# A change to a kernel

A Trainium2 kernel in raw Bass. Each change is traced through the code before it is run; then its result is given, and at the end why.

## The inputs

From the reference program:

~~~python
D_MODEL = 1024
BATCH = 1
SEQ = 256
DEPTH = 2
RMS_EPS = 1e-6
ROPE_THETA = 500000.0
Q_BLOCK = 128
A_HEADS = 8
A_KV_HEADS = 2
A_HEAD_DIM = 64
A_ROT = A_HEAD_DIM // 4
IDX_HEADS = 8
IDX_DIM = 32
IDX_ROT = IDX_DIM // 4
IDX_TOPK_MAX = 256
SC_W = 512
SC_KERNEL = 3
GM_W = 512
GM_GROUPS = 4
GM_GROUP_W = GM_W // GM_GROUPS
GM_CHUNK = 128
M_DINNER = 512
M_HEAD_DIM = 64
M_HEADS = M_DINNER // M_HEAD_DIM
M_GROUPS = 2
M_STATE = 64
M_CONV = 4
M_CHUNK = 128
M_BC = M_GROUPS * M_STATE
M_XBC = M_DINNER + 2 * M_BC
N_BRANCH = 4
BRANCH_W = 512
N_EXPERTS = 16
N_EXPERT_GROUPS = 4
EXPERTS_PER_GROUP = N_EXPERTS // N_EXPERT_GROUPS
TOP_K = 2
D_FF_EXPERT = 512
A_Q = A_HEADS * A_HEAD_DIM
A_KV = A_KV_HEADS * A_HEAD_DIM
IDX_Q = IDX_HEADS * IDX_DIM
IN_SPLITS = (A_Q, A_KV, A_KV, IDX_Q, IDX_DIM, IDX_HEADS,
             SC_W, SC_W, SC_W,
             2 * GM_W,
             M_DINNER, M_XBC, M_HEADS,
             N_BRANCH * D_MODEL)
IN_COLS = sum(IN_SPLITS)
~~~

The reference program's inputs, by name, type and shape:

~~~text
x: float32 [1, 256, 1024]
c: float32 [1, 1024]
positions: int32 [1, 256]
ada_w: float32 [2, 1024, 6144]
ada_b: float32 [2, 6144]
norm1_g: float32 [2, 1024]
w_in: float32 [2, 1024, 9008]
q_norm_g: float32 [2, 64]
k_norm_g: float32 [2, 64]
sc_conv_w: float32 [2, 3, 512]
g_v_norm_g: float32 [2, 512]
g_spatial_w: float32 [2, 4, 128, 128]
g_spatial_b: float32 [2, 4, 128]
m_conv_w: float32 [2, 4, 768]
m_conv_b: float32 [2, 768]
m_dt_bias: float32 [2, 8]
m_a_log: float32 [2, 8]
m_d: float32 [2, 8]
m_norm_g: float32 [2, 512]
w_branch: float32 [2, 4, 512, 1024]
w_out: float32 [2, 1024, 1024]
norm2_g: float32 [2, 1024]
router_w: float32 [1024, 16]
router_bias: float32 [16]
exp_w_gate: float32 [2, 16, 1024, 512]
exp_w_up: float32 [2, 16, 1024, 512]
exp_w_down: float32 [2, 16, 512, 1024]
~~~

## The kernel

This version passes the check below. Parts that the changes do not touch are left out, as marked.

~~~python
import math
from contextlib import ExitStack
import numpy as np
import concourse.bass as bass
from concourse import mybir
F32 = mybir.dt.float32
F32R = mybir.dt.float32r
I32 = mybir.dt.int32
ALU = mybir.AluOpType
ACT = mybir.ActivationFunctionType
AX_X = mybir.AxisListType.X
P = 128
D_MODEL, SEQ, DEPTH = 1024, 256, 2
TT = SEQ // P
KD = D_MODEL // P
W = 512
HK = KD // 2
# ... lines 18 to 24 left out
NE, EG, EPG, FF = 16, 4, 4, 512
# ... lines 26 to 31 left out
PR = {}
# ... lines 33 to 88 left out
PROJ_JOBS = ["C", "B", "A", "xbc", "gv", "z", "gu", "scc", "scx", "scb"]
PROJ_JOBS += [f"g{i}{j}" for i in BRANCH_ORDER for j in range(2)] + ["o0", "o1"]
S_JOBS = ["h1_0", "h1_1", "qiT", "kiT"]
# ... lines 92 to 96 left out
V_JOBS = ["h1_2", "h1_3", "wsT"]
# ... lines 98 to 110 left out
BY_UNIT = {f"b{i}{j}1": UNITS.index((f"b{i}{j}", 0)) for i in BRANCH_ORDER for j in range(2)}
BY_CHUNK = {"gate10": 0, "gate11": 1, "mod67": 3, "mod89": 5}
V_PLAIN = [n for n in V_JOBS if n not in BY_UNIT and n not in BY_CHUNK and n != "pad"]
NVR = len(V_PLAIN)
NPJ, NSJ, NVJ = len(PROJ_JOBS), len(S_JOBS), len(V_JOBS)
# ... lines 116 to 122 left out
def hybrid_trunk(nc, x, c, positions, ada_w, ada_b, norm1_g, w_in, q_norm_g, k_norm_g, sc_conv_w,
# ... lines 124 to 127 left out
    with ctx:
# ... lines 129 to 134 left out
        def sem(name):
            return ctx.enter_context(nc.semaphore(name))
        bank = ctx.enter_context(nc.psum_tensor("bank", [P, 8, W], F32))
# ... lines 138 to 140 left out
        hT = sb("hT", [KD, SEQ])
        scratch = sb("scratch", [TT * D_MODEL])
        merged = scratch[:, :].rearrange("p (t d) -> p t d", t=TT)
# ... lines 144 to 166 left out
        modc = sb("modc", [2, 2, KD])
# ... lines 168 to 218 left out
        rt1 = sb("rt1", [7, TT, NE])
# ... lines 220 to 239 left out
        h2_high = part_of("oT_gv", "h2_high", 0, [KD, SEQ])
# ... lines 241 to 246 left out
        xn_high = part_of("P_sb", "xn_high", 0, [TT, D_MODEL])
        xn_low = part_of("scratch", "xn_low", 0, [TT, D_MODEL])
# ... lines 249 to 271 left out
        s_ready, s_evac = sem("s_ready"), sem("s_evac")
        v_ready, v_evac = sem("v_ready"), sem("v_evac")
# ... lines 274 to 279 left out
        xn_ready, modc_ready = sem("xn_ready"), sem("modc_ready")
# ... lines 281 to 297 left out
        xn_rounded, xn_split, rows_rounded, rows_ready = (
            sem("xn_rounded"), sem("xn_split"), sem("rows_rounded"), sem("rows_ready"))
# ... lines 300 to 302 left out
        dense_gated, dense_added, pads = sem("dense_gated"), sem("dense_added"), sem("pads")
        columns_in = sem("columns_in")
        first_half_in, piece_rounded, piece_split = sem("first_half_in"), sem("piece_rounded"), sem("piece_split")
# ... lines 306 to 312 stand in the diff
        scoresT_in, scoresT_ready = sem("scoresT_in"), sem("scoresT_ready")
        o_rounded, o_split = sem("o_rounded"), sem("o_split")
        h_rounded, h_split = sem("h_rounded"), sem("h_split")
# ... lines 316 to 325 left out
        def columns_of(n):
            return slice(0, SMALL if UNITS[n][0] == "B" else W)
        def ps(name):
            if name in S_JOBS:
                return bank[:, 6 + S_JOBS.index(name) % 2, :]
            return bank[:, 4 + V_JOBS.index(name) % 2, :]
# ... lines 332 to 336 left out
        def _(sp):
# ... lines 338 to 358 left out
            for l in range(DEPTH):
# ... lines 360 to 363 left out
                for n, (name, h) in enumerate(UNITS):
                    s = n % RING
                    ks = slice(HK * h, HK * h + HK)
# ... lines 367 to 422 left out
        def _(pool):
# ... lines 424 to 449 left out
            for f in range(EG):
                pool.memset(order[:, 0, f:f + 1], float(f)).then_inc(consts, 1)
                pool.memset(order[:, 1, f:f + 1], float(EG - 1 - f)).then_inc(consts, 1)
# ... lines 453 to 487 left out
        def _(pe):
# ... lines 489 to 498 left out
            for l in range(DEPTH):
# ... lines 500 to 577 left out
                def busy(n):
                    for _ in range(n):
                        mm(bank[:, 2, 0:SEQ], ident[:, :], future[:, :], start=True, stop=True)
# ... lines 581 to 689 left out
                mm(b[:, 16:32], ones[:, :], da, start=True, stop=True).then_inc(v_ready, 1)
                chan_project(b_scx, split_unit(), 1, 0, range(CT), h_early).then_inc(units_read, 1)
                pe.wait_ge(p_ready, l + 1)
                for i in range(4):
# ... lines 694 to 706 left out
                    pe.wait_ge(s_evac, l * NSJ + S_JOBS.index(f"PT{i}b") + 1 + 2)
# ... lines 708 to 714 left out
                def cumulative(ch):
                    pe.wait_ge(R_ready, l * 2 + ch + 1)
                    for hh in range(2):
                        b = begin("v", f"ab{ch}{hh}")
                        mm(b[:, :], ones[:, :], scratch[:, ch * 1024 + hh * W:ch * 1024 + hh * W + W],
                           start=True, stop=True).then_inc(v_ready, 1)
                def chunk_output(ch):
# ... lines 722 to 726 left out
                    last.then_inc(v_ready, 1)
# ... lines 728 to 744 left out
                pe.wait_ge(s_evac, l * NSJ + S_JOBS.index("states") + 1 + 2)
                mm(b[:, :], xbcT[:, 5, P:2 * P], prevd[:, :], start=True, stop=True).then_inc(v_ready, 1)
# ... lines 747 to 750 left out
                for q in range(2):
# ... lines 752 to 757 left out
                    last.then_inc(v_ready, 1)
# ... lines 759 to 768 left out
                for n, (i, j) in enumerate(GATE_STEPS):
# ... lines 770 to 790 left out
                    for t in range(TT):
# ... lines 792 to 796 left out
                        last.then_inc(units_read if t else v_ready, 1)
# ... lines 798 to 801 left out
                for j in range(2):
                    b = begin("proj", f"o{j}")
                    o_out.append([b[:, t, :] for t in range(TT)])
                    if j == 0:
                        pe.wait_ge(s_evac, l * NSJ + S_JOBS.index("mT1") + 1 + 2)
# ... lines 807 to 810 left out
                pe.wait_ge(s_evac, l * NSJ + S_JOBS.index("mT3") + 1 + 2)
# ... lines 812 to 815 left out
                def turn_normed(t):
                    pe.wait_ge(xn_ready, l * 6 + 4 + 2 * t)
                    for kind, q, k0 in (("s", t, 0), ("v", 2 + t, HK)):
                        b = begin(kind, f"h2_{q}")
                        for k in range(HK):
                            last = tr(b[:, k * P:k * P + P], merged[:, t, (k0 + k) * P:(k0 + k + 1) * P], ident[:, :])
                        last.then_inc(s_ready if kind == "s" else v_ready, 1)
                tok_project(o_out[1], w1, 1, 0, W, h_late, tiles=(1,), ks=range(0, 2))
                turn_normed(0)
                tok_project(o_out[1], w1, 1, 0, W, h_late, tiles=(1,), ks=range(2, HK)).then_inc(units_read, 1)
                busy(7)
                turn_normed(1)
                def h_moe(kk):
                    return h2_high[:, kk, :], h_low[:, kk, :]
                b = begin("v", "router")
                pe.wait_ge(rw_split, 2)
                for t in range(TT):
                    ts = slice(t * P, t * P + P)
                    if t == 1:
                        busy(2)
                    for k in range(KD):
                        if k % HK == 0:
                            pe.wait_ge(h2_split, l * 3 + (1 if t == 0 else 2 + k // HK))
                        mm(b[0:2 * NE, ts], rw_parts[:, k, :], h2_high[:, k, ts], start=k == 0, stop=False,
                           skip_group_check=True)
                        last = mm(b[0:NE, ts], rw_parts[:, k, 0:NE], h_low[:, k, ts], start=False, stop=k == KD - 1,
                                  skip_group_check=True)
                last.then_inc(scoresT_in, 1)
                busy(1)
                pe.wait_ge(scoresT_ready, l + 1)
                for t in range(TT):
                    last = mm(b[:, SEQ + t * NE:SEQ + t * NE + NE], scoresT[:, t * P:t * P + P], fold[0:2 * NE, :],
# ... lines 848 to 854 stand in the diff
                mm(b[:, 0:EG], ones[:, :], g1, start=False, stop=True, skip_group_check=True).then_inc(v_ready, 1)
                b = begin("v", "place")
                mm(b[:, 0:2 * EG].rearrange("p (t g) -> p t g", t=TT), tri[:, :], rt1[:, 5, :, 0:EG], start=True,
                   stop=False, skip_group_check=True)
# ... lines 859 to 865 stand in the diff
                        last = mm(b[:, 0:ROWS], part[:, t, k * P:k * P + P], pick[:, t, :], start=n == 0, stop=n == 3,
                                  skip_group_check=True)
                    last.then_inc(v_ready if k % 2 else s_ready, 1)
                def backs():
# ... lines 870 to 874 left out
                    last.then_inc(v_ready, 1)
# ... lines 876 to 885 left out
                    last.then_inc(v_ready, 1)
# ... lines 887 to 956 left out
                for e in range(NE):
# ... lines 958 to 994 left out
                    if e == 1:
                        pe.wait_ge(s_evac, (l + 1) * NSJ + 2)
                        pe.wait_ge(v_evac, (l + 1) * NVJ + 2)
# ... lines 998 to 1007 left out
        def _(act):
# ... lines 1009 to 1014 left out
            for l in range(DEPTH):
                seen = {"s": 0, "proj": 0}
                def round_expert_unit(n):
# ... lines 1018 to 1025 left out
                    A(w_high[high_at(n)][:, :, :], ring[:, n % RING, :, :], ACT.Copy).then_inc(w_rounded, 1)
                def round_first_units():
                    act.wait_ge(units_read, l * UNITS_L + MOE0 + RING)
                    act.wait_ge(first_half_in, (l + 1) * 16)
                    high = w_high[high_at(0)]
                    for k in range(HK):
                        if k == 2:
# ... lines 1033 to 1038 stand in the diff
                    A(high[:, 2:, :], ring[:, 1, 2:, :], ACT.Copy).then_inc(w_rounded, 1)
                def round_mixer(n, layer=l):
                    cols = columns_of(n)
# ... lines 1042 to 1044 left out
                    A(mixer_high[n][:, :, cols], ring[:, n % RING, :, cols], ACT.Copy).then_inc(w_rounded, 1)
                def round_after(name):
                    round_mixer(ROUND_AFTER[name])
                def round_branch(i):
                    A(o_high[:, :, :], oT[:, i, :, :], ACT.Copy).then_inc(o_rounded, 1)
                def job(kind, name):
                    if name in ROUND_BEFORE:
                        round_mixer(ROUND_BEFORE[name])
                    jobs = S_JOBS if kind == "s" else PROJ_JOBS
                    assert jobs[seen[kind]] == name, (name, jobs[seen[kind]])
                    seen[kind] += 1
                    if kind == "s":
                        act.wait_ge(s_ready, l * NSJ + seen[kind])
                    else:
                        act.wait_ge(units_read, l * UNITS_L + UNITS.index((name, 1)) + 1 + RING)
                    return ps(name) if kind == "s" else pj(name)
# ... lines 1061 to 1067 left out
                def root(norm, t, mean_in, mean_count):
# ... lines 1069 to 1071 left out
                    A(st[:, 2, t:t + 1], st[:, 0, TT + t:TT + t + 1], ACT.Sqrt, scale=1.0 / D_MODEL,
                      bias=st[:, 1, t:t + 1]).then_inc(rs_ready, 1)
                def first_statistics():
# ... lines 1075 to 1084 left out
                    A(merged[:, 0, :], x_sb[:, 0, :], ACT.Copy, scale=st[:, 2, 2:3]).then_inc(xn_ready, 1)
                def second_square(t, j):
                    act.wait_ge(x_half, l * 4 + 2 * t + j + 1)
                    half = slice(j * W, j * W + W)
                    A(merged[:, t, half], x_sb[:, t, half], ACT.Square, accum_out=st[:, 0, TT * j + t:TT * j + t + 1]
                      ).then_inc(sq_ready if j else half_squared, 1)
                def second_norm(t):
                    root(2, t, half_mean, l * TT + t + 1)
                    act.wait_ge(rstd_ready, (2 * l + 1) * TT + t + 1)
                    A(merged[:, t, W:], x_sb[:, t, W:], ACT.Copy, scale=st[:, 2, 2 + t:3 + t]).then_inc(xn_ready, 1)
                def first_modulate():
                    act.wait_ge(modc_ready, l * 2 + 1)
                    for q in range(2):
                        b = job("s", f"h1_{q}")
                        for k in range(2):
                            kk = 2 * q + k
# ... lines 1101 to 1106 stand in the diff
                    for k in range(HK):
# ... lines 1108 to 1113 stand in the diff
                if l == 0:
                    round_mixer(0)
                first_modulate()
                act.wait_ge(s_evac, l * NSJ + S_JOBS.index("h1_1") + 1 + 2)
                A(h_high[:, 0:HK, :], hT[:, 0:HK, :], ACT.Copy).then_inc(h_rounded, 1)
                act.wait_ge(v_evac, l * NVJ + V_JOBS.index("h1_3") + 1 + 2)
                A(h_high[:, HK:, :], hT[:, HK:, :], ACT.Copy).then_inc(h_rounded, 1)
# ... lines 1121 to 1141 left out
                A(st[:, 4, 0:16], st[:, 3, 0:16], ACT.Exp, scale=-1.0).then_inc(dt_exp, 1)
# ... lines 1143 to 1149 left out
                copy(qiT[:, :, :], b[:, :].rearrange("p (g s) -> p g s", g=2)).then_inc(s_evac, 1)
# ... lines 1151 to 1153 left out
                last.then_inc(s_evac, 1)
# ... lines 1155 to 1158 left out
                def relu(t, g):
                    ns = (t + 1) * P
                    for u in range(2):
# ... lines 1162 to 1165 left out
                        A(scratch[:, (n % 2) * W:(n % 2) * W + 2 * ns], b[:, 0:2 * ns], ACT.Relu).then_inc(s_evac, 1)
# ... lines 1167 to 1174 left out
                for half in range(2):
                    b = job("s", f"qT{half}")
                    copy(qT[:, 2 * half:2 * half + 2, :], b[:, :].rearrange("p (i s) -> p i s", i=2)
                         ).then_inc(s_evac, 1)
# ... lines 1179 to 1182 left out
                last.then_inc(s_evac, 1)
                act.wait_ge(proj_evac, l * NPJ + PROJ_JOBS.index("gv") + 1 + 2)
# ... lines 1185 to 1190 left out
                if l == 0:
                    act.wait_ge(rw_in, 32)
                    A(rw_parts[:, :, 0:NE], rw[:, :, :], ACT.Copy).then_inc(rw_rounded, 1)
# ... lines 1194 to 1199 left out
                def exponentials(t):
                    act.wait_ge(max_ready, l * 2 + t + 1)
                    lo, hi = (0, P) if t == 0 else (P, 3 * P)
                    for hd in range(AH):
                        last = A(P_sb[:, hd, lo:hi], P_sb[:, hd, lo:hi], ACT.Exp, scale=AD ** -0.5,
                                 bias=st[:, 14 + t, hd:hd + 1], accum_out=st[:, 16 + t, hd:hd + 1])
# ... lines 1206 to 1217 left out
                for t in range(TT):
                    b = job("s", f"xs{t}")
                    copy(xs_tok[:, t, :], b[:, :]).then_inc(s_evac, 1)
                b = job("s", "Bt")
                copy(Btok[:, :], b[:, 0:P]).then_inc(s_evac, 1)
                exponentials(1)
                round_mixer(GATE0 - 2)
                act.wait_ge(units_read, l * UNITS_L + UNITS.index(("scx", 1)) + 1 + RING)
                copy(cx[:, :, 2:], pj("scx").rearrange("p b (m s) -> p (b m) s", m=2)).then_inc(cx_in, 1)
                for i in range(4):
                    for u in range(2):
                        hd = i + 4 * u
                        b = job("s", f"PT{i}{'ab'[u]}")
                        copy(PT[:, hd * 3 * P:(hd + 1) * 3 * P], b[:, 0:3 * P]).then_inc(s_evac, 1)
# ... lines 1232 to 1236 left out
                    last.then_inc(s_evac, 1)
# ... lines 1238 to 1241 left out
                copy(scT[:, :, :, :], b[:, :].rearrange("p (c g s) -> p c g s", c=2, g=2)).then_inc(s_evac, 1)
# ... lines 1243 to 1252 left out
                copy(prevd[64:128, 256:512], b[64:128, 256:512]).then_inc(s_evac, 1)
# ... lines 1254 to 1258 left out
                act.wait_ge(v_ready, l * NVR + V_PLAIN.index("yoff") + 1)
                round_mixer(GATE0 + 2)
                act.wait_ge(v_ready, l * NVR + V_PLAIN.index("y1") + 1)
# ... lines 1262 to 1272 left out
                for n, (i, j) in enumerate(GATE_STEPS):
                    u = GATE0 + 3 * n
                    if i == 3 and j == 0:
                        for q in range(2):
                            b = job("s", f"odT{q}")
                            for m in range(2):
                                mt = 2 * q + m
                                last = A(oT[:, 3, mt, :], b[:, m * SEQ:m * SEQ + SEQ], ACT.Copy,
                                         scale=pcol[:, PR["mng"] + mt:PR["mng"] + mt + 1])
                            last.then_inc(s_evac, 1)
                        act.wait_ge(s_evac, l * NSJ + S_JOBS.index("odT1") + 1 + 2)
# ... lines 1284 to 1287 left out
                    if n == len(GATE_STEPS) - 1:
                        act.wait_ge(units_read, l * UNITS_L + UNITS.index((f"g{i}{j}", 0)) + 1 + RING)
# ... lines 1290 to 1296 left out
                round_merged(1)
                round_mixer(MOE0 - 1)
                table(ACT.Sqrt, 2 * l + 1)
# ... lines 1300 to 1319 stand in the diff
                copy(scoresT, b[0:2 * NE, 0:SEQ]).then_inc(scoresT_ready, 1)
# ... lines 1321 to 1330 stand in the diff
                    if e < DENSE:
                        A(sg.rearrange("p (b m) s -> p b (m s)", b=2), bank[:, 0:2, :], ACT.Silu).then_inc(silu_done, 1)
                    else:
                        n = CAPS[e // EPG]
                        A(sg_rows[0:n, :], bank[0:n, 0, :], ACT.Silu).then_inc(silu_done, 1)
                def round_hidden(e):
                    if e < DENSE:
                        act.wait_ge(hid_made, l * NE + e + 2)
                        A(hid_high[:, :, :], hid, ACT.Copy).then_inc(hid_rounded, 1)
                    else:
                        n = CAPS[e // EPG]
                        act.wait_ge(hidT_in, l * (NE - DENSE) + e - DENSE + 1)
                        A(hidT_high[:, :, 0:n], bank[:, 1, :].rearrange("p (m s) -> p m s", m=CT)[:, :, 0:n], ACT.Copy
# ... lines 1344 to 1347 left out
                act.wait_ge(s_evac, (l + 1) * NSJ + 2)
                act.wait_ge(v_evac, l * NVJ + V_JOBS.index(f"rows{KD - 1}") + 1 + 2)
                A(rows_high[:, :, :], rowsT[:, :, :], ACT.Copy).then_inc(rows_rounded, 1)
# ... lines 1351 to 1367 left out
        def _(dve):
            V = nc.vector
            count = [0]
            def step(ins):
                count[0] += 1
                return ins.then_inc(dve_step, 1)
            def settle():
                dve.wait_ge(dve_step, count[0])
# ... lines 1376 to 1442 left out
            for l in range(DEPTH):
                seen = [0]
                def job(name):
                    assert V_JOBS[seen[0]] == name, (name, V_JOBS[seen[0]])
                    seen[0] += 1
                    if name in BY_UNIT:
                        dve.wait_ge(units_read, l * UNITS_L + BY_UNIT[name] + 1 + RING)
                    elif name in BY_CHUNK:
                        dve.wait_ge(acc_used, l * GATE_CHUNKS + BY_CHUNK[name] + 1 + 2)
                    else:
                        dve.wait_ge(v_ready, l * NVR + V_PLAIN.index(name) + 1)
                    return ps(name)
                def evacuated():
                    dve.wait_ge(v_evac, l * NVJ + seen[0] + 2)
# ... lines 1457 to 1475 left out
                def mod_cols(norm, layer):
                    a0 = (0 if norm == 1 else 3) * KD
                    step(V.tensor_tensor(modc[:, norm - 1, 1, :], mod_sum[:, norm - 1, 0:KD], col("adab", a0, KD),
                                         ALU.add))
                    step(V.tensor_tensor(modc[:, norm - 1, 0, :], mod_sum[:, norm - 1, KD:], col("adab", a0 + KD, KD),
                                         ALU.add))
                    settle()
                    V.scalar_tensor_tensor(out=modc[:, norm - 1, 0, :], in0=modc[:, norm - 1, 0, :], scalar=1.0,
# ... lines 1484 to 1486 left out
                def first_modulate():
                    for q in range(2, 4):
                        b = job(f"h1_{q}")
                        for k in range(2):
                            kk = 2 * q + k
                            last = V.tensor_scalar(hT[:, kk, :], b[:, k * SEQ:k * SEQ + SEQ],
                                                   modc[:, 0, 0, kk:kk + 1], modc[:, 0, 1, kk:kk + 1],
                                                   ALU.mult, ALU.add)
# ... lines 1495 to 1501 stand in the diff
                                               ALU.mult, ALU.add)
                    last.then_inc(v_evac, 1)
                def take_columns(layer):
                    dve.wait_ge(columns_in, layer + 1)
                    step(V.tensor_copy(mod_sum[:, 0, :], bank[:, 3, PROWS:PROWS + 2 * KD]))
                    V.tensor_copy(pcol[:, 0:PROWS], bank[:, 3, 0:PROWS]).then_inc(pcol_ready, 1)
                    settle()
# ... lines 1509 to 1516 left out
                V.tensor_scalar(merged[:, 1, :], x_sb[:, 1, :], st[:, 2, 3:4], None, ALU.mult).then_inc(xn_ready, 1)
# ... lines 1518 to 1524 left out
                for h in range(2):
                    hs = slice(HK * h, HK * h + HK)
                    dve.wait_ge(h_rounded, l * 2 + h + 1)
                    V.tensor_tensor(h_low[:, hs, :], hT[:, hs, :], h_high[:, hs, :], ALU.subtract).then_inc(h_split, 1)
# ... lines 1529 to 1590 left out
                for t in range(TT):
                    ns = (t + 1) * P
                    for g in range(2):
                        for u in range(2):
                            dve.wait_ge(s_evac, l * NSJ + S_JOBS.index(f"dot{t}{g}{u}") + 1 + 2)
# ... lines 1596 to 1623 left out
                V.tensor_tensor(wsT[:, :, :], b[:, :].rearrange("p (g t) -> p g t", g=GG), bcast(tri[:, :], 1, GG),
                                ALU.mult).then_inc(v_evac, 1)
# ... lines 1626 to 1639 left out
                def take_logits(t, pair):
                    lo, hi = (0, P) if t == 0 else (P, 3 * P)
                    for i in (2 * pair, 2 * pair + 1):
# ... lines 1643 to 1645 left out
                        for u in range(2):
# ... lines 1647 to 1650 left out
                            if u == 1:
                                ins.then_inc(v_evac, 1)
# ... lines 1653 to 1656 left out
                def normalise(t):
                    lo, hi = (0, P) if t == 0 else (P, 3 * P)
# ... lines 1659 to 1762 left out
                def skip_y(ch):
                    b = job(f"y{ch}")
                    V.tensor_tensor(y_sb[:, ch, :], y_sb[:, ch, :], b[:, :], ALU.add).then_inc(v_evac, 1)
# ... lines 1766 to 1784 left out
                dve.wait_ge(proj_evac, l * NPJ + PROJ_JOBS.index("scb") + 1 + 2)
# ... lines 1786 to 1790 left out
                V.tensor_tensor(yo.rearrange("p (h q) -> p h q", h=MH), b[:, :].rearrange("p (h q) -> p h q", h=MH),
                                bcast(dtA[:, 3, 1, :], 2, MP), ALU.mult).then_inc(v_evac, 1)
# ... lines 1793 to 1798 left out
                dve.wait_ge(proj_evac, l * NPJ + PROJ_JOBS.index("gu") + 1 + 2)
                for q in range(2):
# ... lines 1801 to 1807 left out
                    last.then_inc(v_evac, 1)
                dve.wait_ge(proj_evac, l * NPJ + PROJ_JOBS.index("z") + 1 + 2)
# ... lines 1810 to 1830 left out
                def take_sums(name):
                    b = job(name)
                    if name[0] == "g":
# ... lines 1834 to 1836 left out
                        V.tensor_tensor(gate_bc[:, 0, j * W:j * W + W], gate_bc[:, 0, j * W:j * W + W], b[:, :],
                                        ALU.add).then_inc(v_evac, 1)
                    else:
                        part = {"mod67": 0, "mod89": 1}[name]
                        V.tensor_copy(mod_sum[:, 1, part * KD:part * KD + KD], b[:, 0:KD]).then_inc(v_evac, 1)
                def split_merged(j):
                    for q in (2 * j, 2 * j + 1):
                        dve.wait_ge(mT_rounded, l * 4 + q + 1)
                        b = ps(f"mT{q}")
                        V.tensor_tensor(h_low[:, 2 * q:2 * q + 2, :], b[:, :].rearrange("p (k s) -> p k s", k=2),
                                        h1_high[j][:, 2 * (q % 2):2 * (q % 2) + 2, :], ALU.subtract
                                        ).then_inc(s_evac, 1)
                for n, (i, j) in enumerate(GATE_STEPS):
# ... lines 1850 to 1854 left out
                    dve.wait_ge(proj_evac, l * NPJ + PROJ_JOBS.index(f"g{i}{j}") + 1 + 2)
                    split_mixer(GATE0 + 3 * n + 4)
                    for t in range(TT):
# ... lines 1858 to 1860 left out
                        V.tensor_tensor(dst, gsig[j][:, t, :], b[:, :], ALU.mult).then_inc(v_evac, 1)
# ... lines 1862 to 1886 left out
                def add_output(t, j):
# ... lines 1888 to 1890 left out
                    else:
                        dve.wait_ge(units_read, l * UNITS_L + UNITS.index((f"o{j}", 1)) + 1 + RING)
                    gated = V.tensor_tensor(merged[:, t, half], pj(f"o{j}")[:, t, :], gate_bc[:, 0, half], ALU.mult)
# ... lines 1894 to 1896 left out
                    else:
                        gated.then_inc(proj_evac, 1)
                        dve.wait_ge(proj_evac, l * NPJ + PROJ_JOBS.index(f"o{j}") + 1 + 2)
                    V.tensor_tensor(x_sb[:, t, half], x_sb[:, t, half], merged[:, t, half], ALU.add
                                    ).then_inc(x_half, 1)
                def half_sums(t):
                    dve.wait_ge(half_squared, l * TT + t + 1)
                    V.tensor_scalar(st[:, 1, t:t + 1], st[:, 0, t:t + 1], 1.0 / D_MODEL, EPS, ALU.mult, ALU.add
                                    ).then_inc(half_mean, 1)
                def second_norm(t):
                    rstd(2, t)
                    V.tensor_scalar(merged[:, t, 0:W], x_sb[:, t, 0:W], st[:, 2, 2 + t:3 + t], None, ALU.mult
                                    ).then_inc(xn_ready, 1)
                def split_second(n, ks, ts):
                    dve.wait_ge(h2_rounded, l * 3 + n + 1)
                    V.tensor_tensor(h_low[:, ks, ts], hT[:, ks, ts], h2_high[:, ks, ts], ALU.subtract
                                    ).then_inc(h2_split, 1)
                add_output(0, 0)
                half_sums(0)
                add_output(0, 1)
# ... lines 1917 to 1931 stand in the diff
                    if e < DENSE:
                        V.tensor_tensor(hid.rearrange("p (b m) s -> p b (m s)", b=2),
                                        sg.rearrange("p (b m) s -> p b (m s)", b=2), bank[:, 2:4, :], ALU.mult
# ... lines 1935 to 1940 left out
                def split_hidden(e):
                    dve.wait_ge(hid_rounded, l * NE + e + 1)
                    if e < DENSE:
                        V.tensor_tensor(hid_low[:, :, :], hid, hid_high[:, :, :], ALU.subtract).then_inc(hid_ready, 1)
                    else:
                        n = CAPS[e // EPG]
                        V.tensor_tensor(hidT_low[:, :, 0:n], bank[:, 1, :].rearrange("p (m s) -> p m s", m=CT)[:, :, 0:n],
                                        hidT_high[:, :, 0:n], ALU.subtract).then_inc(hid_ready, 1)
# ... lines 1949 to 1968 left out
                def gate_dense(t):
                    V.tensor_tensor(merged[:, t, :], merged[:, t, :], gate_bc[:, 1, :], ALU.mult
                                    ).then_inc(dense_gated, 1)
                def add_gated(t):
                    dve.wait_ge(dense_gated, l * TT + t + 1)
                    V.tensor_tensor(x_sb[:, t, :], x_sb[:, t, :], merged[:, t, :], ALU.add).then_inc(dense_added, 1)
# ... lines 1975 to 1977 left out
                R = lambda i: rt1[:, i, :, :]
                G = lambda i: rt1[:, i, :, :].rearrange("p t (g k) -> p t g k", g=EG)
                LG = lambda i: rt1[:, i, :, 0:EG]
                def op(out_, a, b_, o):
                    step(V.tensor_tensor(out_, a, b_, o))
                job("router")
                dve.wait_ge(sig_ready, l + 1)
# ... lines 1985 to 2004 stand in the diff
                    settle()
                    op(dst, val, bcast(rt1[:, tmp, :, 0], 2, n_), ALU.is_equal)
                    settle()
                    op(dst, dst, bcast(rank[:, 0:n_], 1, TT), ALU.mult)
                    settle()
                    step(V.tensor_reduce(rt1[:, tmp, :, 1], dst, AX_X, ALU.max))
                    settle()
                    op(dst, dst, bcast(rt1[:, tmp, :, 1], 2, n_), ALU.is_equal)
# ... lines 2013 to 2018 stand in the diff
                weighed = rk[:, 48:64].rearrange("p (r g) -> p r g", r=EG)
                placed = rk[:, 64:80].rearrange("p (g r) -> p g r", g=EG)
                spot = rk[:, 80:88].rearrange("p (t g) -> p t g", t=TT)
# ... lines 2022 to 2025 left out
                step(V.scalar_tensor_tensor(out=key, in0=b[:, 0:EG], scalar=float(EG), in1=order[:, 1, :],
                                            op0=ALU.mult, op1=ALU.add))
                settle()
                dve.sem_inc(v_evac, 1)
                op(above, bcast(key, 1, EG), bcast(key, 2, EG), ALU.is_gt)
                settle()
                step(V.tensor_reduce(place_of, above, AX_X, ALU.add))
                settle()
                op(is_at, bcast(place_of, 1, EG), bcast(order[:, 0, :], 2, EG), ALU.is_equal)
                settle()
                op(weighed, is_at, bcast(order[:, 0, :], 1, EG), ALU.mult)
                settle()
                step(V.tensor_reduce(key, weighed, AX_X, ALU.add))
                settle()
                V.tensor_copy(group_id[:, :], key).then_inc(group_ready, 1)
                op(placed, is_at.rearrange("p r g -> p g r"), bcast(order[:, 2, :], 1, EG), ALU.mult)
                settle()
                step(V.tensor_reduce(offset, placed, AX_X, ALU.add))
                settle()
                b = job("place")
                V.tensor_tensor(spot, b[:, 0:2 * EG].rearrange("p (t g) -> p t g", t=TT), bcast(offset, 1, TT), ALU.add
                                ).then_inc(v_evac, 1)
                evacuated()
                op(spot, spot, LG(5), ALU.mult)
                settle()
                step(V.tensor_reduce(row_of, spot, AX_X, ALU.add))
                settle()
# ... lines 2053 to 2062 stand in the diff
                    else:
                        dve.wait_ge(piece_rounded, l * HK + count)
                    V.tensor_tensor(w_low[:, n, ks, :], ring[:, n, ks, :], w_high[high_at(n)][:, ks, :], ALU.subtract
# ... lines 2066 to 2071 stand in the diff
                step(V.tensor_scalar(LG(5), LG(5), 1.0, BIG, ALU.subtract, ALU.mult))
                settle()
                op(G(2), G(1), bcast(LG(5), 3, EPG), ALU.add)
# ... lines 2075 to 2083 left out
                step(V.tensor_reduce(rt1[:, 6, :, 0], R(3), AX_X, ALU.add))
                settle()
                step(V.reciprocal(rt1[:, 6, :, 1], rt1[:, 6, :, 0]))
                settle()
                op(comb[:, :, :], R(3), bcast(rt1[:, 6, :, 1], 2, NE), ALU.mult)
                settle()
                step(V.tensor_reduce(own_w, comb[:, :, :].rearrange("p t (g k) -> p t k g", g=EG), AX_X, ALU.add))
# ... lines 2091 to 2099 left out
                last.then_inc(v_evac, 1)
# ... lines 2101 to 2105 left out
                last.then_inc(v_evac, 1)
                if "pad" in V_JOBS:
                    seen[0] += 1
                    dve.wait_ge(v_evac, l * NVJ + NVJ - 1 + 2)
                    dve.sem_inc(v_evac, 1)
# ... lines 2111 to 2114 left out
                V.tensor_tensor(rows_low[:, :, :], rowsT[:, :, :], rows_high[:, :, :], ALU.subtract).then_inc(rows_ready, 1)
# ... lines 2116 to 2198 left out
~~~

## The check

Each version is built for the chip and then run in the instruction-level simulator with its race detector on. The run must end, and the outputs must be finite and agree with the reference within bounds. A version can fail by a data race, a semaphore race, a deadlock, NaN or inf, wrong values, a read of memory that it has not written, or a refusal by the build. The simulator fills memory that was never written with NaN and refuses most reads of bytes that still belong to an earlier tile. The race detector takes semaphore waits and drains, with what follows from them, as order. Queue order serves between TensorE's matmuls and transposes, except in the row-tile case below; on another engine it does not order a compute instruction's write after an earlier compute instruction's read, whatever the distance. It also counts as data races, when nothing orders them, two engines on one PSUM bank and 32-partition quadrant, reads included; two matmuls from different row tiles of one tiling mode into one bank and quadrant; and two Pool instructions in which different Q7 cores both read or both write the same 16 partitions, the cores being counted from each operand's start partition. A wait on an engine's compute instruction covers its earlier compute instructions. Most reads of SBUF or PSUM bytes last written under another tensor's name are refused, padding included.

## Change 1, to the kernel above

~~~diff
--- before.py
+++ after.py
@@ -306,7 +306,7 @@
         w_rounded, w_split, w_split_pool = sem("w_rounded"), sem("w_split"), sem("w_split_pool")
         x_tile, x_half, rstd_ready = sem("x_tile"), sem("x_half"), sem("rstd_ready")
         o_first, sq_ready = sem("o_first"), sem("sq_ready")
-        half_squared, half_mean = sem("half_squared"), sem("half_mean")
+        half_squared, half_mean, shared_in = sem("half_squared"), sem("half_mean"), sem("shared_in")
         rw_rounded, rw_split = sem("rw_rounded"), sem("rw_split")
         h_moved, h2_rounded, h2_split = sem("h_moved"), sem("h2_rounded"), sem("h2_split")
         mT_rounded = sem("mT_rounded")
@@ -848,7 +848,7 @@
                               start=True, stop=True, skip_group_check=True)
                 last.then_inc(v_ready, 1)
                 b = begin("v", "count")
-                busy(6)
+                busy(3)
                 pe.wait_ge(gsel_ready, l + 1)
                 g0, g1 = rt1[:, 5, 0, 0:EG], rt1[:, 5, 1, 0:EG]
                 mm(b[:, 0:EG], ones[:, :], g0, start=True, stop=False, skip_group_check=True)
@@ -859,7 +859,7 @@
                 mm(b[:, EG:2 * EG], ones[:, :], g0, start=False, stop=True, skip_group_check=True).then_inc(v_ready, 1)
                 busy(5)
                 pe.wait_ge(pick_ready, l + 1)
-                pe.wait_ge(xn_split, l + 1)
+                pe.wait_ge(xn_split, (l + 1) * TT)
                 for k in range(KD):
                     b = begin("sv"[k % 2], f"rows{k}")
                     for n, (part, t) in enumerate(((xn_high, 0), (xn_high, 1), (xn_low, 0), (xn_low, 1))):
@@ -1033,6 +1033,8 @@
                             act.wait_ge(slot_loaded[0], l * (16 * SLOT_L[0]) + 16 * (SLOT_MIX[0] + 1))
                         A(high[:, k, :], ring[:, 0, k, :], ACT.Copy).then_inc(
                             w_rounded if k == HK - 1 else piece_rounded, 1)
+                    take_rows(4)
+                    take_rows(6)
                     act.wait_ge(slot_loaded[1], l * (16 * SLOT_L[1]) + 16 * (SLOT_MIX[1] + 1))
                     high = w_high[high_at(1)]
                     A(high[:, 0:2, :], ring[:, 1, 0:2, :], ACT.Copy).then_inc(piece_rounded, 1)
@@ -1101,6 +1103,9 @@
                             last = A(hT[:, kk, :], b[:, k * SEQ:k * SEQ + SEQ], ACT.Identity,
                                      scale=modc[:, 0, 0, kk:kk + 1], bias=modc[:, 0, 1, kk:kk + 1])
                         last.then_inc(s_evac, 1)
+                def round_normed(t):
+                    act.wait_ge(xn_ready, l * 6 + 4 + 2 * t)
+                    A(xn_high[:, t, :], merged[:, t, :], ACT.Copy).then_inc(xn_rounded, 1)
                 def second_modulate(t):
                     act.wait_ge(modc_ready, l * 2 + 2)
                     b = job("s", f"h2_{t}")
@@ -1108,6 +1113,10 @@
                         last = A(hT[:, k, t * P:t * P + P], b[:, k * P:k * P + P], ACT.Identity,
                                  scale=modc[:, 1, 0, k:k + 1], bias=modc[:, 1, 1, k:k + 1])
                     last.then_inc(s_evac, 1)
+                    if t == 0:
+                        act.wait_ge(v_ready, l * NVR + V_PLAIN.index("h2_2") + 1)
+                        A(hT[:, HK, 0:P], ps("h2_2")[:, 0:P], ACT.Identity, scale=modc[:, 1, 0, HK:HK + 1],
+                          bias=modc[:, 1, 1, HK:HK + 1]).then_inc(shared_in, 1)
                 if l == 0:
                     table(ACT.Sqrt, 0)
                 first_statistics()
@@ -1300,20 +1309,20 @@
                 second_square(0, 0)
                 second_square(0, 1)
                 second_norm(0)
+                round_normed(0)
                 second_square(1, 0)
                 second_modulate(0)
-                second_square(1, 1)
-                second_norm(1)
+                act.wait_ge(shared_in, l + 1)
                 act.wait_ge(s_evac, l * NSJ + S_JOBS.index("h2_0") + 1 + 2)
                 act.wait_ge(v_evac, l * NVJ + V_JOBS.index("h2_2") + 1 + 2)
                 A(h2_high[:, :, 0:P], hT[:, :, 0:P], ACT.Copy).then_inc(h2_rounded, 1)
+                second_square(1, 1)
+                second_norm(1)
                 second_modulate(1)
                 act.wait_ge(s_evac, l * NSJ + S_JOBS.index("h2_1") + 1 + 2)
                 A(h2_high[:, 0:HK, P:], hT[:, 0:HK, P:], ACT.Copy).then_inc(h2_rounded, 1)
                 act.wait_ge(v_evac, l * NVJ + V_JOBS.index("h2_3") + 1 + 2)
                 A(h2_high[:, HK:, P:], hT[:, HK:, P:], ACT.Copy).then_inc(h2_rounded, 1)
-                act.wait_ge(xn_ready, l * 6 + 6)
-                A(xn_high[:, :, :], merged, ACT.Copy).then_inc(xn_rounded, 1)
                 table(ACT.Sigmoid, 8 + l)
                 act.wait_ge(scoresT_in, l + 1)
                 b = ps("router")
@@ -1321,10 +1330,13 @@
                 act.wait_ge(v_ready, l * NVR + V_PLAIN.index("router") + 1)
                 A(rt1[:, 0, :, :], b[:, SEQ:SEQ + TT * NE].rearrange("p (t e) -> p t e", t=TT), ACT.Sigmoid
                   ).then_inc(sig_ready, 1)
-                for k in range(0, KD, 2):
+                round_normed(1)
+                def take_rows(k):
                     b = job("s", f"rows{k}")
                     A(rowsT[:, k, :], b[:, 0:ROWS], ACT.Identity, scale=modc[:, 1, 0, k:k + 1],
                       bias=modc[:, 1, 1, k:k + 1]).then_inc(s_evac, 1)
+                take_rows(0)
+                take_rows(2)
                 def silu_gate(e):
                     act.wait_ge(units_read, l * UNITS_L + MOE0 + gate_unit(e) + 2 + RING)
                     act.wait_ge(hid_made, l * NE + e + 1)
@@ -1495,7 +1507,7 @@
                         last.then_inc(v_evac, 1)
                 def second_modulate(t):
                     b = job(f"h2_{2 + t}")
-                    for k in range(HK):
+                    for k in range(1 if t == 0 else 0, HK):
                         kk = HK + k
                         last = V.tensor_scalar(hT[:, kk, t * P:t * P + P], b[:, k * P:k * P + P],
                                                modc[:, 1, 0, kk:kk + 1], modc[:, 1, 1, kk:kk + 1],
@@ -1917,15 +1929,17 @@
                 second_norm(0)
                 add_output(1, 0)
                 half_sums(1)
+                second_modulate(0)
                 add_output(1, 1)
-                second_modulate(0)
                 second_norm(1)
                 split_second(0, slice(0, KD), slice(0, P))
                 second_modulate(1)
                 for h in range(2):
                     split_second(1 + h, slice(HK * h, HK * h + HK), slice(P, SEQ))
-                dve.wait_ge(xn_rounded, l + 1)
-                V.tensor_tensor(xn_low[:, :, :], merged, xn_high[:, :, :], ALU.subtract).then_inc(xn_split, 1)
+                def split_normed(t):
+                    dve.wait_ge(xn_rounded, l * TT + t + 1)
+                    V.tensor_tensor(xn_low[:, t, :], merged[:, t, :], xn_high[:, t, :], ALU.subtract).then_inc(xn_split, 1)
+                split_normed(0)
                 def hidden(e):
                     dve.wait_ge(silu_done, l * NE + e + 1)
                     dve.wait_ge(units_read, l * UNITS_L + MOE0 + up_unit(e) + 2 + RING)
@@ -1985,20 +1999,14 @@
                 dve.sem_inc(v_evac, 1)
                 op(R(1), R(0), bcast(rbias[:, :], 1, TT), ALU.add)
                 settle()
-                op(rt1[:, 2, :, 0:2 * EG].rearrange("p t (g k) -> p t g k", g=EG), G(1)[:, :, :, 0:2], G(1)[:, :, :, 2:4],
-                   ALU.max)
-                op(rt1[:, 3, :, 0:2 * EG].rearrange("p t (g k) -> p t g k", g=EG), G(1)[:, :, :, 0:2], G(1)[:, :, :, 2:4],
-                   ALU.min)
-                settle()
-                hi = rt1[:, 2, :, 0:2 * EG].rearrange("p t (g k) -> p t g k", g=EG)
-                lo = rt1[:, 3, :, 0:2 * EG].rearrange("p t (g k) -> p t g k", g=EG)
-                op(LG(4), hi[:, :, :, 0], hi[:, :, :, 1], ALU.max)
-                op(LG(5), hi[:, :, :, 0], hi[:, :, :, 1], ALU.min)
-                op(LG(6), lo[:, :, :, 0], lo[:, :, :, 1], ALU.max)
-                settle()
-                op(LG(5), LG(5), LG(6), ALU.max)
-                settle()
-                op(LG(4), LG(4), LG(5), ALU.add)
+                pair = rt1[:, 2, :, 0:3 * EG].rearrange("p t (g k) -> p t g k", g=EG)
+                top = rt1[:, 3, :, 0:2 * EG].rearrange("p t (g k) -> p t g k", g=EG)
+                op(top, G(1)[:, :, :, 0:2], G(1)[:, :, :, 2:4], ALU.max)
+                op(pair[:, :, :, 0:2], G(1)[:, :, :, 0:2], G(1)[:, :, :, 2:4], ALU.add)
+                settle()
+                op(pair[:, :, :, 2], top[:, :, :, 0], top[:, :, :, 1], ALU.add)
+                settle()
+                step(V.tensor_reduce(LG(4), pair, AX_X, ALU.max))
                 settle()
                 def first_of(val, n_, rank, tmp, dst):
                     step(V.tensor_reduce(rt1[:, tmp, :, 0], val, AX_X, ALU.max))
@@ -2013,6 +2021,7 @@
                     settle()
                 first_of(LG(4), EG, rank, 6, LG(5))
                 dve.sem_inc(gsel_ready, 1)
+                split_normed(1)
                 key, place_of, offset = rk[:, 0:EG], rk[:, 4:4 + EG], rk[:, 8:8 + EG]
                 above = rk[:, 16:32].rearrange("p (g h) -> p g h", g=EG)
                 is_at = rk[:, 32:48].rearrange("p (r g) -> p r g", r=EG)
@@ -2053,10 +2062,12 @@
                 for t in range(TT):
                     last = V.tensor_scalar(pick[:, t, :], row_id[:, :], row_of[:, t:t + 1], None, ALU.is_equal)
                 last.then_inc(pick_ready, 1)
-                for k in range(1, KD, 2):
+                def take_rows(k):
                     b = job(f"rows{k}")
                     V.tensor_scalar(rowsT[:, k, :], b[:, 0:ROWS], modc[:, 1, 0, k:k + 1], modc[:, 1, 1, k:k + 1],
                                     ALU.mult, ALU.add).then_inc(v_evac, 1)
+                take_rows(1)
+                take_rows(3)
                 def split_piece(n, ks, count, done):
                     if done is w_split:
                         dve.wait_ge(w_rounded, l * UNITS_L + MOE0 + n + 1)
@@ -2066,6 +2077,8 @@
                                     ).then_inc(done, 1)
                 for k in range(HK):
                     split_piece(0, slice(k, k + 1), k + 1, w_split if k == HK - 1 else piece_split)
+                take_rows(5)
+                take_rows(7)
                 split_piece(1, slice(0, 2), HK, piece_split)
                 split_piece(1, slice(2, HK), None, w_split)
                 step(V.tensor_scalar(dense, row_of, 0.0, None, ALU.is_lt))
~~~

### Trace

1. The diff, hunk by hunk.
- A new semaphore `shared_in`.
- PE: `busy(6)` becomes `busy(3)`; dummy matmuls into bank 2.
- PE: the wait before the `rows{k}` jobs becomes `xn_split >= (l + 1) * TT`.
- ACT: `take_rows(4)` and `take_rows(6)` move inside `round_first_units`; banks 6/7, `rowsT`, `s_ready`, `s_evac`.
- ACT: new `round_normed(t)`; reads `merged[:, t, :]`, writes `xn_high[:, t, :]`, increments `xn_rounded` per tile.
- ACT `second_modulate(0)`: a new read of `ps("h2_2")[:, 0:P]`, a write of `hT[:, HK, 0:P]`, an increment of `shared_in`.
- ACT order: `round_normed(0)` follows `second_norm(0)`; the first `h2_high` copy moves before `second_square(1, 1)`; the whole-tensor `xn_high` copy goes.
- ACT: `round_normed(1)` after the sigmoid; `take_rows(0)`, `take_rows(2)`.
- DVE `second_modulate(0)` starts at k = 1.
- DVE order: `second_modulate(0)` before `add_output(1, 1)`; `split_normed(0)`; `xn_split` per tile.
- DVE: a new formula for the group score in `rt1` slots 2, 3, 4.
- DVE: `split_normed(1)` after `gsel_ready`.
- DVE: `take_rows(1)`, `(3)` before the `split_piece(0, ...)` loop, `(5)`, `(7)` after it.

2. The bank of `h2_2`. In `turn_normed(0)` the pair `("v", 2 + t, HK)` gives `begin("v", "h2_2")`, and PE writes four transposes `b[:, k * P:k * P + P]`, k = 0..3, columns 0..511, all 128 partitions. `ps` returns `bank[:, 4 + V_JOBS.index(name) % 2, :]` for a name outside `S_JOBS`; DVE takes `h2_2` through its `job`, which asserts it is in `V_JOBS`. So the whole job is one bank, 4 or 5. The last transpose increments `v_ready` to `l * NVR + V_PLAIN.index("h2_2") + 1`.

3. The two readers of that bank. DVE `job("h2_2")` waits for `v_ready >= l * NVR + V_PLAIN.index(name) + 1`, then runs `V.tensor_scalar` for k = 1, 2, 3: columns 128..255, 256..383, 384..511, into `hT[:, 5..7, 0:128]`. ACT waits with `act.wait_ge(v_ready, l * NVR + V_PLAIN.index("h2_2") + 1)`, the same value, then reads columns 0..127 into `hT[:, 4, 0:128]`. Both reads cover partitions 0..127, all four quadrants. Is one ordered after the other?
- ACT after DVE: the ACT waits before the read are `xn_ready >= 4` (`round_normed(0)`, l = 0), `x_half >= 3` (`second_square(1, 0)`), `modc_ready`, `s_ready` for `h2_0` and `v_ready`. The latest DVE instruction behind these is the add in `add_output(1, 0)`, which comes before DVE's `second_modulate(0)`. The wait `v_evac >= ... index("h2_2") + 1 + 2` stands after the read, not before it.
- DVE after ACT: the DVE waits before its three reads are `half_squared >= l * TT + 2` in `half_sums(1)` and `v_ready`. `half_squared` reaches 2 from ACT's `second_square(1, 0)`, which precedes ACT's `second_modulate(0)`. `shared_in` is waited on only by `act.wait_ge(shared_in, l + 1)`; DVE has no wait on it.
- Through PE: `v_ready` for `h2_2` is raised before either read, so it carries no order between them.

The Trainium skill, "PSUM — Partial Sum Buffer", states that ScalarE and VectorE reading one bank and quadrant at once collide even on disjoint columns, and the check counts such a pair as a data race, reads included. The two reads are unordered in layer 0 and again in layer 1.

4. Is something met earlier? `round_normed(0)` waits for `xn_ready >= l * 6 + 4`: 4 and 10, the same value PE uses in `turn_normed(0)`. The count of 6 per layer is two for the first norm and two per tile of the second, ACT's `merged[:, t, W:]` and DVE's `merged[:, t, 0:W]`. Value 4 needs both tile-0 increments, since DVE's `second_norm(1)` depends on ACT's later root and ACT's own `second_norm(1)` comes later on its queue. The read of `merged[:, 0, :]` is covered. The write to `xn_high[:, 0, :]` reuses `P_sb` earlier than before; the readers of `P_sb` are in lines left out, though the attention ends before the output projection that `x_half` depends on.

5. The release of the `h2_2` bank. `v_evac` for this job is raised by DVE's k = 3 instruction alone, so it no longer covers ACT's read. The next job on the same parity is two places on; after `h2_3` PE begins `router`. Its matmuls wait for `h2_split >= l * 3 + 1`, raised by `split_second(0, ...)` after `h2_rounded >= l * 3 + 1`, raised by ACT's copy behind `act.wait_ge(shared_in, l + 1)`. That chain orders the overwrite after ACT's read.

6. The `hT` to `h2_high` copy. `A(h2_high[:, :, 0:P], hT[:, :, 0:P], ...)` reads k = 0..3 (covered by `s_evac` for `h2_0`), k = 4 (`shared_in`: 1, then 2) and k = 5..7 (`v_evac` for `h2_2`). All eight blocks are written and waited for.

7. Cycles in the new order. ACT's copy needs DVE's `second_modulate(0)`, which needs `half_squared` 2 and PE's `turn_normed(0)`; both come from work earlier on ACT's queue. DVE's `add_output(1, 1)` waits on `units_read` for `o1`, raised by PE after `turn_normed(0)` without help from ACT's later lines. ACT's `second_square(1, 1)` then gets `x_half` 4. No wait points back along this chain.

8. `xn_rounded` and `xn_split`. Each now rises twice per layer. `split_normed(0)` waits for 1 (l = 0) and 3 (l = 1); `split_normed(1)` for 2 and 4; PE waits for `xn_split` 2 and 4. `round_normed(1)` waits for `xn_ready` 6 and 12 and follows the sigmoid, which depends on PE's router job only. `xn_low` overlays `scratch`, like `merged`: `split_normed(0)` overwrites tile 0 in place. ACT's read of tile 0 is covered by `xn_rounded`; PE's transposes of it by the `v_ready` waits of DVE's jobs. Tile 1 lies in other bytes and is split after `xn_rounded` 2.

9. The row jobs. ACT takes 0, 2, 4, 6 and DVE 1, 3, 5, 7, so the job order asserts hold if `round_first_units` is called before any further s job; the call site is left out. PE's `rows5` needs the slot freed by an earlier DVE evacuation, done before `split_piece(0, ...)`. The splits wait on `piece_rounded` and `w_rounded` from ACT's unit-0 copies, which precede `take_rows(4)`. `round_first_units` waits for `units_read >= l * UNITS_L + MOE0 + RING`, by its count the units before the expert phase. No cycle shows in the printed lines.

10. The group score. For values a, b, c, d the old code gives the sum of the two largest. The new one takes the maximum of a + c, b + d and max(a, c) + max(b, d). If the two largest are a and c, or b and d, the first two terms hold the sum; otherwise the third does, and no term exceeds it. Slot 2 uses 12 of 16 columns, all written before the reduce, with `settle()` between dependent steps. `LG(5)` and slot 6 are written by `first_of` before being read. The values are unchanged.

11. Weighing. Counts, job order and arithmetic close. The one open fault is step 3: ACT reads columns 0..127 and DVE columns 128..511 of the `h2_2` bank, both released by the same `v_ready` value and with no wait between them. It is unordered on every schedule and is met in layer 0 at the second modulation of tile 0. The forecast is a data race in the form of a PSUM bank conflict.

Verdict before the run: it fails with a data race (chance of passing: 4 in 100).

### Result

The version failed with a data race.

~~~text
PsumBankConflict: PSUM bank conflict (core 0): DVE READ(bank) and the earlier Activation READ(bank) both use PSUM bank 5, partitions 0-31, and nothing orders them: the earlier instruction is Activation instruction #187 and engine DVE is only synchronized with Activation instructions through #182.
Prior Instruction I-10159 : ACT Activation wait:S[v_ready]>=30 out=[dt.float32@hT_set+1024:[[2048, 128], [1, 128]]] in=[dt.float32@bank_set+2560:[[4096, 128], [1, 128]], dt.float32@modc_set+28:[[32, 128], [1, 1]], dt.float32@modc_set+20:[[32, 128], [1, 1]], 0] func=ActivationFunctionType.Identity  update:S[shared_in]++1
Current Instruction I-12149 : DVE TensorScalarPtr wait:S[v_ready]>=30 out=[dt.float32@hT_set+1280:[[2048, 128], [1, 128]]] in=[dt.float32@bank_set+2688:[[4096, 128], [1, 128]], dt.float32@modc_set+21:[[32, 128], [1, 1]], dt.float32@modc_set+29:[[32, 128], [1, 1]]] op0=AluOpType.mult reverse0=False op1=AluOpType.add reverse1=False apply_transpose=False is_tensor_scalar_addr=False is_scalar_tensor_tensor=False is_tensor_tensor_scan=False negate_second_output=False 
~~~

## Trying a fix

Step 3 found it. The message's PSUM bank 5 is the bank of `h2_2`: Activation #187 and DVE's TensorScalarPtr both wait only for `v_ready` 30, and DVE knows Activation through #182. DVE needs a wait on `shared_in`, which #187 already raises. No other printed job of the change is shared.

~~~diff
--- before.py
+++ after.py
@@ -1508,4 +1508,6 @@
                 def second_modulate(t):
                     b = job(f"h2_{2 + t}")
+                    if t == 0:
+                        dve.wait_ge(shared_in, l + 1)
                     for k in range(1 if t == 0 else 0, HK):
                         kk = HK + k
~~~

All three DVE reads now follow the ACT read, and `v_evac` for `h2_2` covers both readers. `shared_in` reaches 1 and 2, matching `l + 1`. ACT needs only `x_half` from `add_output(1, 0)`, `modc_ready` and PE's transposes first, so no cycle shows. The remaining risk is a hidden second fault: early writes of `xn_high` over `P_sb`, or unit-0 rounding before the last row jobs, whose overlays and call site are left out. Chance of passing: 82 in 100.

The patched version passed the check.

The run confirms that `dve.wait_ge(shared_in, l + 1)` closes the conflict in both layers and that nothing behind it fails; the patched version was not run on a chip. The patch cures the fault and keeps ACT's share of `h2_2`, giving up the overlap of the two reads. ACT could instead wait for the `v_evac` count of `h2_2` before its read; that was not run. The forecast's "needs only" omits `half_mean`, `rstd_ready` and `xn_ready`, all raised earlier.

## Why change 1 failed

The deciding rule is in the check and in the Trainium skill, "PSUM — Partial Sum Buffer": two engines on one bank and 32-partition quadrant must be ordered, reads included, whatever the columns. Before the change DVE alone read all four blocks of `h2_2`, so no order between readers was needed.

A chip could be harmed too, if the two reads meet in time: by that skill, overlapping ScalarE and VectorE reads raise `PSUM_COLLISION` and mostly return wrong data; not run on a chip.

The trace in hindsight. Step 3 decided it, and it holds: it compared the waits of both readers. One sentence of step 4 is not exact: it puts the readers of `P_sb` in lines left out, but ACT's `exponentials(t)`, which is printed, also reads `P_sb`; the forecast does not rest on it. The message settles step 2's "4 or 5" as bank 5. Step 4 left the early write of `xn_high[:, 0, :]` open, and step 9 rested on the unprinted call site of `round_first_units`; the patched version kept both and passed. Step 5 took the job order around `router` from the PE code, with `V_JOBS` partly left out; its remark that `v_evac` does not cover ACT's read no longer applies to the patched version. Step 3's claim for layer 1 follows from the loop, but the failing run stopped before showing it. The trace named no second fault, and the passing run showed none.

To carry over. When a change hands part of a PSUM evacuation to a second engine, compute the bank and quadrants of both reads; where they share one, look for an order between the two readers, by a direct wait or by a chain of waits through other engines. A shared wait on the producer does not order them, and disjoint columns do not help.
